# A change to a kernel

A Trainium2 kernel in raw Bass. Each change is traced through the code before it is run; then its result is given, and at the end why.

## The inputs

From the reference program:

~~~python
D_MODEL = 2048
BATCH = 1
SEQ = 512
DEPTH = 1
DEC_BATCH = 8
DEC_SEQ = 8
PAST_LEN = 2048
PAGE_SIZE = 128
N_HEADS = 8
QK_NOPE_DIM = 128
QK_ROPE_DIM = 64
V_HEAD_DIM = 128
Q_RANK = 512
KV_RANK = 256
MLA_WIDTH = N_HEADS * V_HEAD_DIM
MLA_SCALE = (QK_NOPE_DIM + QK_ROPE_DIM) ** -0.5
ROPE_THETA = 10000.0
Q_BLOCK = 128
POOL_GROUPS = 4
POOL_WINDOWS = (2, 4, 8, 16)
POOL_GROUP_DIM = 128
POOL_WIDTH = POOL_GROUPS * POOL_GROUP_DIM
POOL_STATE_LEN = 15
MEM_TOKENS = 256
MEM_HEADS = 4
MEM_HEAD_DIM = 128
MEM_WIDTH = MEM_HEADS * MEM_HEAD_DIM
D_MIX = MLA_WIDTH + POOL_WIDTH + MEM_WIDTH
D_IN = Q_RANK + KV_RANK + QK_ROPE_DIM + POOL_WIDTH + MEM_WIDTH + D_MIX
SPLIT_POINTS = (Q_RANK, Q_RANK + KV_RANK, Q_RANK + KV_RANK + QK_ROPE_DIM,
                Q_RANK + KV_RANK + QK_ROPE_DIM + POOL_WIDTH,
                Q_RANK + KV_RANK + QK_ROPE_DIM + POOL_WIDTH + MEM_WIDTH)
RMS_EPS = 1e-6
kernel_name = "hymba_mla_pool_memory_decode_step"
~~~

The reference program's inputs, by name, type and shape:

~~~text
x_prompt: float32 [1, 512, 2048]
x_sample: float32 [8, 8, 2048]
mem_prompt: float32 [1, 256, 2048]
cache_ckv: float32 [1, 160, 128, 256]
cache_krope: float32 [1, 160, 128, 64]
page_table: int32 [8, 16]
state_pool: float32 [1, 8, 15, 512]
cache_mem_k: float32 [1, 8, 256, 4, 128]
cache_mem_v: float32 [1, 8, 256, 4, 128]
attn_norm: float32 [1, 2048]
mem_norm: float32 [1, 2048]
w_in: float32 [1, 2048, 3904]
q_a_norm: float32 [1, 512]
w_q_b: float32 [1, 512, 8, 192]
kv_a_norm: float32 [1, 256]
w_k_b: float32 [1, 256, 8, 128]
w_v_b: float32 [1, 256, 8, 128]
w_pool: float32 [1, 4, 128, 128]
pool_scale: float32 [1, 512]
w_mem_kv: float32 [1, 2048, 1024]
w_out: float32 [1, 2048, 2048]
final_norm: float32 [2048]
~~~

## The kernel

This version passes the check below. Parts that the changes do not touch are left out, as marked.

~~~python
import math
from contextlib import ExitStack
import numpy as np
import concourse.bass as bass
from concourse import mybir
F32 = mybir.dt.float32
F32R = mybir.dt.float32r
I32 = mybir.dt.int32
ALU = mybir.AluOpType
ACT = mybir.ActivationFunctionType
AX = mybir.AxisListType.X
P = 128
D = 2048
SEQ = 512
DB, DS = 8, 8
NS = DB * DS
T = SEQ + NS
# ... lines 18 to 20 left out
PAST, PAGE = 2048, 128
NPAGE = PAST // PAGE
NH, NOPE, ROPE, DV = 8, 128, 64, 128
QR, KVR = 512, 256
KV = KVR + ROPE
SCALE = (NOPE + ROPE) ** -0.5
# ... lines 27 to 45 left out
def f32(ap):
    return ap.bitcast(F32)
# ... lines 48 to 59 left out
def place(nc, below, name, shape, dtype=F32):
    with nc.sbuf_tensor(f"{name}_below", [P, max(below, 4) // 4], F32):
        if below:
            with nc.sbuf_tensor(name, shape, dtype) as one:
                return one
    with nc.sbuf_tensor(name, shape, dtype) as one:
        return one
class Map:
    def __init__(self, nc, start):
        self.nc, self.at = nc, start
    def __call__(self, name, shape, dtype=F32):
        one = place(self.nc, self.at, name, shape, dtype)
        self.at += 4 * math.prod(shape[1:])
        return one
# ... lines 74 to 76 left out
    def sem(self, name):
        one = self.held.enter_context(self.nc.semaphore(name))
        self.used.append(one)
        return one
# ... lines 81 to 84 left out
        for one in self.old_used:
# ... lines 86 to 113 left out
    before = u - (HI if u < FIRST + SPL else SPL)
# ... lines 115 to 135 left out
FIRST_X, WARM = 2 * P, 12
ROUND_ROWS = ((1, 2), (3, 4), (), (5,), (6,), (), (), ())
def front_stage(nc, a, s):
    with ExitStack() as ctx:
        sem = s.sem
        xraw, xhi, xlo, gx = s.xraw, s.xhi, s.xlo, s.gx
        at = Map(nc, 0)
# ... lines 143 to 152 left out
        at = Map(nc, mem)
# ... lines 154 to 163 left out
        def by_seq(ap):
            return ap[:, UPAD + SEQ:ULEN].rearrange("p (b t) -> p b t", t=UEXT)
# ... lines 166 to 168 left out
        x_hi, m_hi, m_lo, gx_in, gx0_in, kv_raw = sem("p_xhi"), sem("p_mhi"), sem("p_mlo"), sem("p_gmem"), sem("p_gx"), sem("p_kvraw")
        m_chain, m_root, evac, evac_v, ident = sem("p_mchain"), sem("p_mroot"), sem("p_evac"), sem("p_evac_v"), sem("p_ident")
        tab, xn = sem("p_tables"), [sem("p_xn0"), sem("p_xn1")]
        x_lo, sq, chain, root = sem("p_xlo"), sem("p_sq"), sem("p_chain"), sem("p_root")
# ... lines 173 to 175 left out
        tail, tail_sb, st_in = sem("p_tail"), sem("p_tail_sb"), sem("p_state_in")
        x0_hi, x0_lo = sem("p_x0hi"), sem("p_x0lo")
# ... lines 178 to 192 left out
        with nc.Block() as block:
# ... lines 194 to 301 left out
            def _(act):
# ... lines 303 to 328 left out
                for c, (k0, k1) in enumerate(X_CHUNKS):
                    act.wait_ge(xt_landed[c], 16)
                    for k in range(k0, k1):
                        if k == 1:
# ... lines 333 to 341 stand in the diff
                            load_row(k - 12)
                        if k % KV_K == KV_K - 1 or k == KD - 1:
                            act.wait_ge(x_hi, k + 1)
                            part = unit_rows(k // KV_K)
                            act.activation(xs[:, part, 0:NS], f32(xhi[:, part, SEQ:T]), ACT.Copy).then_inc(xs_hi, 1)
# ... lines 347 to 396 left out
            def _(dve):
                n = [0]
                def link(ins):
                    n[0] += 1
                    ins.then_inc(chain, 1)
                    dve.wait_ge(chain, n[0])
# ... lines 403 to 408 left out
                dve.tensor_tensor(s.wlo[:, 0, 0:KV], s.wraw[:, 0, 0:KV], f32(hi_slot(s, 0)[:, 0:KV]), ALU.subtract).then_inc(w0_lo, 1)
                for k in range(KD):
                    if k == 1:
# ... lines 412 to 418 stand in the diff
                                                 in1=f32(xhi[:, k, cols]), op0=ALU.mult, op1=ALU.subtract).then_inc(lo_done, 1)
                    if k % KV_K == KV_K - 1 or k == KD - 1:
                        dve.wait_ge(x_lo, k + 1)
                        part = unit_rows(k // KV_K)
                        dve.tensor_copy(xs[:, part, NS:2 * NS], f32(xlo[:, part, SEQ:T])).then_inc(xs_lo, 1)
                def memory(k):
                    dve.wait_ge(m_hi, k + 1)
                    dve.scalar_tensor_tensor(out=mlo[:, k, :], in0=mraw[:, k, :], scalar=gmem[:, k:k + 1],
                                             in1=f32(mhi[:, k, :]), op0=ALU.mult, op1=ALU.subtract).then_inc(m_lo, 1)
                    split_lo(dve, s, mem_unit(k), mem_unit(k) + 1)
                def u_evac(g):
# ... lines 430 to 436 left out
                    dve.tensor_tensor(by_seq(U[:, g, :])[:, :, STATE:UEXT],
                                      acc[:, 1, SEQ - TH:TH].rearrange("p (b t) -> p b t", t=DS),
                                      rbc[:, 1, SEQ - TH:TH].rearrange("p (b t) -> p b t", t=DS), ALU.mult).then_inc(u_ready, 1)
                    dve.tensor_tensor(us[:, g, :], acc[:, 1, SEQ - TH:TH], rbc[:, 1, SEQ - TH:TH], ALU.mult).then_inc(u_ready, 1)
                for i in range(MIXED):
                    memory(2 * i)
                    if i == 2:
                        dve.wait_ge(root, 2)
                        rsqrt(dve, link, rx[:, 1, :], rx[:, 2, :], rx[:, 7, :], rx[:, 3, :])
# ... lines 446 to 456 stand in the diff
                        dve.wait_ge(kv_low, 1)
                        dve.tensor_tensor(s.kvn[0:NS, 4, :], kv_bank(4)[0:NS], th[0:NS, 0:KV], ALU.add).then_inc(kv_raw, 1)
                        for r in range(4):
                            dve.tensor_copy(s.kvn[:, r, :], kv_bank(r)).then_inc(kv_raw, 1)
# ... lines 461 to 533 left out
            def _(pe):
                def latents(u):
                    w = [[v[:, KV * kk:KV * kk + KV] for v in split_pair(s, u)] for kk in range(KV_K)]
                    for kk, k in enumerate(kv_rows(u)):
                        if k == 0:
                            pe.wait_ge(w0_hi, 1)
# ... lines 540 to 552 stand in the diff
                    for kk, k in enumerate(kv_rows(u)):
                        pe.matmul(kv_bank(4), xs[:, k, :], w[kk][0], start=k == 0, stop=False)
                        last = pe.matmul(kv_bank(4), xs[:, k, :], w[kk][1], start=False, stop=k == KD - 1)
                    last.then_inc(s.w_used, 1)
                def memory(k):
                    u = mem_unit(k)
                    pe.wait_ge(m_lo, k + 1)
                    wait_split(pe, s, u)
                    w = split_pair(s, u)
                    for i in range(2):
                        x = (mhi[:, k, P * i:P * i + P], mlo[:, k, P * i:P * i + P])
                        if k == 0 and i == 1:
                            pe.wait_ge(kv_raw, 1)
                        for j in range(2):
                            last = product(pe, m_acc(i, j), x, [v[:, MW * j:MW * j + MW] for v in w], k == 0, k == KD - 1)
                    last.then_inc(s.w_used, 1)
# ... lines 569 to 641 left out
PW = 2 * KVR + PAGE
KW = PW - KVR
KRING, VRING, HRING = 3, 3, 2
VLAG = 5
STEPS = 4 * DB + 6
KEYS = PAST + NS
HEAD_W = 6 * P
DENSE = 4 * (2 * TH + GT * T + T + RAW * SLOT + SPL * SLOT + KD * T + KD)
# ... lines 650 to 665 stand in the diff
        mx, st = at("s_max", [P, 8]), at("s_stat", [P, 8])
        kr_raw = at.at
        kraw = at("k_raw", [P, KRING, 4, KW])
        kr = at("kr_hl", [P, 2, 512], F32R)
        kth = at("kt_hi", [P, HRING, 2, 512], F32R)
        v_raw = at.at
# ... lines 672 to 689 stand in the diff
        assert at.at <= v_raw
        s.early = DENSE + kr_raw, DENSE + at.at
        at = Map(nc, kr_raw)
        s.wqr_lo = at("wqr_lo", [P, 4, NH * ROPE], F32R)
        at.at = kr_raw + 8 * NH * ROPE * 4
        s.wvb_lo, s.wqk_lo = at("wvb_lo", [P, 2, NH * DV], F32R), at("wqk_lo", [P, 2, HEAD_W], F32R)
        ps = lambda n, sh: ctx.enter_context(nc.psum_tensor(n, sh, F32))
# ... lines 697 to 702 stand in the diff
        qn_ps, qn_sb, lat_ps, lat_hi, lat_lo = sem("q_qnp"), sem("q_qns"), sem("q_latp"), sem("q_lathi"), sem("q_latlo")
        rope_ps, roped, qrt_ps, qrt_hi, qrt_lo = sem("q_ropep"), sem("q_roped"), sem("q_qrtp"), sem("q_qrthi"), sem("q_qrtlo")
        kt_ps, kt_sb, vs_done = sem("q_ktp"), sem("q_kts"), sem("q_vs")
        s.middle_sums = z[:, (2 * FEATS - 1) % 3, 0:TH]
        half, z_out, bent, gated = sem("f_half"), sem("f_zout"), sem("f_bent"), sem("f_gated")
# ... lines 708 to 714 stand in the diff
        pv, o_low, o_sb, ot_ps, ot_sb = sem("s_pv"), sem("s_olow"), sem("s_osb"), sem("s_otps"), sem("s_otsb")
        def by_seq(ap, par):
            return ap.rearrange("p (h b t) -> p b h t", h=NH, b=DB)[:, par::2, :, :]
# ... lines 718 to 723 stand in the diff
        def keys_t(t, n):
            return t[:, n % KRING, :, 0:KVR].rearrange("p j (c k) -> p j c k", c=2)
        def key_rope(t, n):
            return t[:, n % KRING, :, KVR:KW]
        def gate_slot(j):
            return (j - GATE[0] + GR) % GT
        with nc.Block() as block:
            @block.sync
            def _(sp):
# ... lines 733 to 775 left out
                refill(8, QPARTS)
                for n in range(STEPS):
                    if n + KRING < QUADS:
                        load_keys(n + KRING)
# ... lines 780 to 786 stand in the diff
                        sp.wait_ge(sc_ps, QUADS)
                        sp.dma_start(s.wqr[:], a["w_qr"]).then_inc(wqr_in, 16)
                        sp.dma_start(s.wvb[:], a["w_vb"]).then_inc(s.wvb_in, 16)
                        for h in range(2):
                            sp.dma_start(s.wqk[:, h, :], a["w_qk"][h]).then_inc(s.wqk_in[h], 16)
# ... lines 792 to 797 stand in the diff
                    for p in range(p0, p1):
                        if p % 2:
                            u = FIRST + p // 2 + SPL
                            split_hi(act, s, min(u, UNITS), min(u + 1, UNITS))
                def fill(p0, p1):
                    for p in range(p0, p1):
                        fill_units(p, p + 1)
                        fill_gates(p, p + 1)
# ... lines 806 to 825 left out
                def exps(b, part):
                    at = mine(b, 0)
                    e = sc[at, 1024 * part:(1024, KEYS)[part]]
                    act.activation(e, e, ACT.Exp, bias=st[at, 1:2], scale=SCALE, accum_out=st[at, 2 + part:3 + part]).then_inc(exped, 1)
                act.activation(sq[:, 0:3, new], s.zq[:, 0:3, new], ACT.Square).then_inc(squared, 1)
                act.activation(sq[:, 0:3, old], s.zq[:, 0:3, old], ACT.Square).then_inc(squared, 1)
# ... lines 832 to 851 stand in the diff
                fill(9, QPARTS)
                for n in range(STEPS):
# ... lines 854 to 856 left out
                    if n < QUADS:
                        act.wait_ge(sc_ps, n + 1)
# ... lines 859 to 867 stand in the diff
                    fill(p0, min(p0 + 1, p1))
                    if n == STEPS - 3:
                        act.wait_ge(wqr_in, 16)
                        act.activation(s.wqr_hi[:], s.wqr[:], ACT.Copy).then_inc(wqr_done, 1)
                    if q == 0 and 2 <= b <= DB + 1:
# ... lines 873 to 875 left out
                        act.activation(ol[:], p_o[NS:2 * NS, 0:KVR], ACT.Copy).then_inc(o_low, 1)
                    if q == 0 and 1 <= b <= DB:
                        act.wait_ge(pa_ps, b)
                        act.activation(pt[:, 0:8, 0:NS], p_p[:].rearrange("p (g r) -> p g r", g=8), ACT.Copy).then_inc(pt_hi, 1)
                    if q == 1 and 1 <= b <= DB:
                        act.wait_ge(pb_ps, b)
# ... lines 882 to 888 stand in the diff
                    m = n - VLAG + 1
# ... lines 890 to 897 left out
            def _(dve):
                n = [0]
                def link(ins):
                    n[0] += 1
                    ins.then_inc(chain, 1)
                    dve.wait_ge(chain, n[0])
                t = [0]
                def tlink(ins):
                    t[0] += 1
                    ins.then_inc(tchain, 1)
                    dve.wait_ge(tchain, t[0])
                def fill_sums(p0, p1):
                    for p in range(p0, p1):
                        j, hf = FRONT + p // 4, p % 2
                        if p % 4 == 1 and p >= 4 and j - 1 in GATE:
                            q = j - 1 - GATE[0]
                            g = gt[:, gate_slot(j - 1), :]
                            dve.wait_ge(bent, q + 1)
                            dve.scalar_tensor_tensor(out=g, in0=th[:], scalar=1.0, in1=g, op0=ALU.add, op1=ALU.mult).then_inc(gated, 1)
                        if p % 4 >= 2 and p < PARTS - 1:
                            if hf:
                                dve.wait_ge(s.w_used, FIRST + p // 2 + 1)
                            else:
                                dve.wait_ge(half, p // 4 + 1)
                            acc = z[:, (2 * j + hf) % 3, 0:TH]
                            if j in GATE:
                                q = j - GATE[0] + GR
                                if hf == 0:
                                    dve.wait_ge(s.spilled[q % GT], 16 * (q // GT))
                                dve.scalar_tensor_tensor(out=gt[:, q % GT, TH * hf:TH * hf + TH], in0=acc, scalar=0.5, in1=rbc[:, hf, :],
                                                         op0=ALU.mult, op1=ALU.mult).then_inc(z_out, 1)
                            else:
                                dve.tensor_tensor(s.qm[:, j - QM[0], TH * hf:TH * hf + TH], acc, rbc[:, hf, :], ALU.mult).then_inc(z_out, 1)
                def fill_units(p0, p1):
                    for p in range(p0, p1):
                        if p % 2:
                            u = FIRST + p // 2 + SPL
                            split_lo(dve, s, min(u, UNITS), min(u + 1, UNITS))
                def fill(p0, p1):
                    for p in range(p0, p1):
                        fill_sums(p, p + 1)
                        fill_units(p, p + 1)
                def keys_lo(n):
# ... lines 941 to 944 left out
                    dve.tensor_tensor(keys_t(klo, n), keys_t(kraw, n),
                                      f32(kth[:, n % 2, :, :]).rearrange("p c (j k) -> p j c k", j=4), ALU.subtract).then_inc(kt_lo, 1)
                def values_lo(m):
                    dve.wait_ge(v_hi, m + 1)
                    dve.tensor_tensor(vlo[:, m % VRING, :, :], vraw[:, m % VRING, :, :], f32(vh[:, m % HRING, :, :]),
                                      ALU.subtract).then_inc(v_lo, 1)
                dve.wait_ge(s.w_used, FIRST)
# ... lines 952 to 958 stand in the diff
                    dve.wait_ge(pre, 1)
                    dve.tensor_tensor(sq[:, 0, cols], sq[:, 0, cols], sq[:, 1, cols], ALU.add).then_inc(pre, 1)
                dve.wait_ge(summed, 1)
                link(dve.tensor_scalar(v[:, new], p_m[:, 0:NS], 1.0 / QR, EPS, ALU.mult, ALU.add))
                dve.wait_ge(rooted, 1)
                link(dve.reciprocal(r[:, new], root[:, new]))
                newton(dve, link, v[:, new], root[:, new], r[:, new])
                dve.wait_ge(tab, 48)
                for k in range(4):
                    dve.scalar_tensor_tensor(out=s.zq[:, k, new], in0=s.zq[:, k, new], scalar=gq[:, k:k + 1], in1=r[:, new],
# ... lines 969 to 979 stand in the diff
                for k in range(4):
# ... lines 981 to 998 stand in the diff
                dve.wait_ge(msk_in, 32)
                for n_ in range(STEPS):
# ... lines 1001 to 1003 left out
                    if n_ < QUADS:
# ... lines 1005 to 1008 left out
                        dve.tensor_tensor_reduce(out=sc[at, 512 * q:512 * q + 512], in0=p_s[at, n_ % 2, :],
                                                 in1=low[at, :], scale=1.0, scalar=-3.0e38, op0=ALU.add, op1=ALU.max,
                                                 accum_out=mx[at, q:q + 1]).then_inc(sc_sb, 1)
                    if q == 3 and b < DB:
                        dve.wait_ge(sc_sb, n_ + 1)
# ... lines 1014 to 1022 stand in the diff
                    p0, p1 = parts_by(n_), parts_by(n_ + 1)
                    if n_:
                        fill_units(min(parts_by(n_ - 1) + 1, p0), p0)
                    fill(p0, min(p0 + 1, p1))
                    if q == 0 and 2 <= b <= DB + 1:
                        dve.wait_ge(o_low, b - 1)
                        dve.wait_ge(inv, b - 1)
                        tlink(dve.tensor_tensor(ol[:], p_o[0:NS, 0:KVR], ol[:], ALU.add))
# ... lines 1031 to 1037 stand in the diff
                        dve.tensor_tensor(pt[:, 0:8, NS:2 * NS], p_p[:].rearrange("p (g r) -> p g r", g=8),
# ... lines 1039 to 1044 stand in the diff
                    if q == 1 and 1 <= b <= DB:
                        dve.wait_ge(pt_hi, 3 * b - 1)
                        dve.tensor_tensor(pt[:, 8:16, NS:2 * NS], p_p[:].rearrange("p (g r) -> p g r", g=8),
                                          f32(pt[:, 8:16, 0:NS]), ALU.subtract).then_inc(pt_lo, 1)
                        e = mine(b - 1, 0)
                        dve.wait_ge(exped, 2 * b)
# ... lines 1051 to 1064 left out
            def _(pe):
                def fill(p0, p1):
                    for p in range(p0, p1):
                        u, hf = FIRST + p // 2, p % 2
                        j, second = FRONT + p // 4, p % 4 >= 2
                        if hf == 0:
                            wait_split(pe, s, u)
                        g = 2 * (p // 4) + hf
                        if not second and g >= 3:
                            pe.wait_ge(z_out, g - 2)
                        w = split_pair(s, u)
                        for kk in range(8):
                            k = kk + 8 * second
                            last = product(pe, z[:, (2 * j + hf) % 3, 0:TH], [x[:, P * kk:P * kk + P] for x in w],
                                           (xhi[:, k, TH * hf:TH * hf + TH], xlo[:, k, TH * hf:TH * hf + TH]), k == 0, k == KD - 1)
                        if hf:
                            last.then_inc(s.w_used, 1)
                        elif second:
                            last.then_inc(half, 1)
# ... lines 1084 to 1093 left out
                pe.wait_ge(normed, 4)
                pe.wait_ge(w_in[0], 16)
                for h in range(NH):
                    for k in range(4):
                        last = pe.matmul(p_o[:, NS * h:NS * h + NS], wqn[:, k, NOPE * h:NOPE * h + NOPE],
# ... lines 1099 to 1108 stand in the diff
                pe.wait_ge(qn_sb, 1)
                pe.wait_ge(kt_sb, 2)
# ... lines 1111 to 1123 left out
                for n in range(STEPS):
                    b, q = divmod(n, 4)
                    p0, p1 = parts_by(n), parts_by(n + 1)
                    if n < QUADS:
# ... lines 1128 to 1132 left out
                        out = p_s[:, n % 2, :]
                        for c in range(2):
                            pe.matmul(out, ql[:, b, c, :], kth[:, n % 2, c, :], start=c == 0, stop=False)
# ... lines 1136 to 1158 stand in the diff
                                                s.ident[mine(b - 1, 0), mine(b - 1, 0)])
                        last.then_inc(pb_ps, 1)
                    m = n - VLAG
                    if 0 <= m < QUADS:
                        if m % 4 == 0:
                            pe.wait_ge(pt_lo, 3 * (m // 4) + 1)
                            if m:
                                pe.wait_ge(o_sb, m // 4)
                        if m % 4 >= 2:
                            pe.wait_ge(pt_lo, 3 * (m // 4) + m % 4)
                        pe.wait_ge(v_lo, m + 1)
                        for j in range(4):
                            g = 4 * (m % 4) + j
# ... lines 1172 to 1185 stand in the diff
                            pe.wait_ge(pt_lo, 3 * (b - 1))
                        for g in range(8):
                            last = pe.transpose(p_p[:, NS * g:NS * g + NS], sc[mine(b - 1, 0), P * g:P * g + P], s.ident[mine(b - 1, 0), mine(b - 1, 0)])
                        last.then_inc(pa_ps, 1)
                    fill(min(p0 + 1, p1), p1)
def rope_heads(dve, link, q, cos, sin, tmp, out, heads, roped):
    q1, q2 = q[:, :, 0:32], q[:, :, 32:64]
    c, sn = over_heads(cos, heads), over_heads(sin, heads)
    link(dve.tensor_tensor(tmp[0], q1, c, ALU.mult))
    link(dve.tensor_tensor(tmp[1], q2, sn, ALU.mult))
    link(dve.tensor_tensor(tmp[2], q1, sn, ALU.mult))
    link(dve.tensor_tensor(tmp[3], q2, c, ALU.mult))
    for o in (0, ROPE):
        dve.tensor_tensor(out[:, :, o:o + 32], tmp[0], tmp[1], ALU.subtract).then_inc(roped, 1)
        dve.tensor_tensor(out[:, :, o + 32:o + 64], tmp[2], tmp[3], ALU.add).then_inc(roped, 1)
# ... lines 1201 to 1225 left out
        at = lambda off, name, shape, dtype=F32R: place(nc, off, name, shape, dtype)
# ... lines 1227 to 1237 left out
        more = TT * 512 + D + 512
# ... lines 1239 to 1242 left out
def attention_stage(nc, a, s):
    with ExitStack() as ctx:
        sem = s.sem
        W = HEAD_W
        wr, wl = s.wqk, s.wqk_lo
        at = Map(nc, 0)
# ... lines 1249 to 1258 left out
        msk = at("causal", [P, SEQ])
# ... lines 1260 to 1262 left out
        at = Map(nc, s.early[1])
        operands = at.at
# ... lines 1265 to 1269 left out
        at = Map(nc, operands)
        qmh, qml = at("qm_hi", [P, MH, SEQ], F32R), s.qm_lo
        kmh, kml = at("km_hi", [P, MH, MT], F32R), at("km_lo", [P, MH, MT], F32R)
        at = Map(nc, s.early[0])
# ... lines 1274 to 1276 left out
        at = Map(nc, 0)
        qp, pp = at("q_pad", [P, 16 * QROW]), at("p_pad", [P, 2, 4 * MROW])
        gp, od = s.gp, s.od
        ps = lambda n, sh: ctx.enter_context(nc.psum_tensor(n, sh, F32))
        p_t, p_s, p_qk, p_o = ps("pa_t", [P, 2, 512]), ps("pa_s", [P, 3, 512]), ps("pa_qk", [P, 2, 512]), ps("pa_o", [P, 512])
        qm_out = sem("o_qmout")
        tab, msk_in, w_in = sem("o_tab"), sem("o_msk"), s.wqk_in
# ... lines 1284 to 1290 left out
        sc_ps, nmax, exped, inv, scaled = sem("a_scps"), sem("a_nmax"), sem("a_exp"), sem("a_inv"), sem("a_scaled")
# ... lines 1292 to 1376 left out
        with nc.Block() as block:
# ... lines 1378 to 1688 left out
            def _(dve):
# ... lines 1690 to 1744 left out
                def rope_low(i):
# ... lines 1746 to 1755 left out
                def maxima(h, i):
# ... lines 1757 to 1760 left out
                    dve.tensor_tensor_reduce(out=p_rows(h, i), in0=sc_rows(i, n), in1=msk[:, SEQ - n:SEQ],
                                             scale=-SCALE, scalar=3.0e38, op0=ALU.add, op1=ALU.min,
# ... lines 1763 to 1777 left out
                def link(ins):
                    n_chain[0] += 1
                    ins.then_inc(g_chain, 1)
                    dve.wait_ge(g_chain, n_chain[0])
# ... lines 1782 to 1794 left out
                def m_divide(n):
                    dve.wait_ge(m_exp, 4 * n + 4)
                    dve.reciprocal(mst[:, n % 2, 3, :], mst[:, n % 2, 2, :]).then_inc(m_inv, 1)
                    dve.wait_ge(m_inv, n + 1)
                    for i in range(4):
                        dve.tensor_scalar(m_probs(n)[:, i, :], m_probs(n)[:, i, :], mst[:, n % 2, 3, i:i + 1], None, ALU.mult).then_inc(m_div, 1)
# ... lines 1801 to 1890 left out
                turned(LASTH, 0)
# ... lines 1892 to 1899 stand in the diff
                m_turned(0)
                m_divide(1)
# ... lines 1902 to 1979 left out
            def _(pe):
# ... lines 1981 to 2031 left out
                def scores(h, i):
# ... lines 2033 to 2130 left out
                def g_value(g, b):
                    if b == 0:
                        pe.wait_ge(gt_hi, 2 * g + 2)
                        if g:
                            pe.wait_ge(gd_sb, g)
                    pe.wait_ge(u_in[4 + b], 16 * g + 16)
                    for m in range(2):
                        last = pe.matmul(p_d, pp[:, m, P * b:P * b + P], unit(8 * g + 4 + b)[:, MW * m:MW * m + MW],
                                         start=b == 0 and m == 0, stop=b == 3 and m == 1)
                    last.then_inc(u_used, 1)
# ... lines 2141 to 2233 left out
                turn(LASTH, 0)
                turn(LASTH, 1)
# ... lines 2236 to 2243 stand in the diff
                g_value(0, 2)
                m_value(0)
# ... lines 2246 to 2287 left out
        sem = s.sem
# ... lines 2289 to 2295 left out
        s.ident, s.ones = sb("ident", [P, P]), sb("ones", [P, P])
        s.xraw, s.xlo = place(nc, 0, "x_raw", [P, KD, T]), place(nc, 0, "x_lo", [P, KD, T], F32R)
# ... lines 2298 to 2400 left out
~~~

## The check

Each version is built for the chip and then run in the instruction-level simulator with its race detector on. The run must end, and the outputs must be finite and agree with the reference within bounds. A version can fail by a data race, a semaphore race, a deadlock, NaN or inf, wrong values, a read of memory that it has not written, or a refusal by the build. The simulator fills memory that was never written with NaN and refuses most reads of bytes that still belong to an earlier tile. The race detector takes semaphore waits and drains, with what follows from them, as order. Queue order serves between TensorE's matmuls and transposes, except in the row-tile case below; on another engine it does not order a compute instruction's write after an earlier compute instruction's read, whatever the distance. It also counts as data races, when nothing orders them, two engines on one PSUM bank and 32-partition quadrant, reads included; two matmuls from different row tiles of one tiling mode into one bank and quadrant; and two Pool instructions in which different Q7 cores both read or both write the same 16 partitions, the cores being counted from each operand's start partition. A wait on an engine's compute instruction covers its earlier compute instructions. Most reads of SBUF or PSUM bytes last written under another tensor's name are refused, padding included.

## Change 1, to the kernel above

~~~diff
--- before.py
+++ after.py
@@ -333,9 +333,9 @@
                             split_hi(act, s, 0, 1, KV)
                         elif k and k % KV_K == 0:
                             split_hi(act, s, k // KV_K, k // KV_K + 1)
-                        if k == 0:
-                            act.activation(xhi[:, 0, 0:FIRST_X], xraw[:, 0, 0:FIRST_X], ACT.Identity, scale=gx[:, 0:1]).then_inc(x0_hi, 1)
-                            act.activation(xhi[:, 0, FIRST_X:T], xraw[:, 0, FIRST_X:T], ACT.Identity, scale=gx[:, 0:1]).then_inc(x_hi, 1)
+                        if k < 2:
+                            act.activation(xhi[:, k, 0:FIRST_X], xraw[:, k, 0:FIRST_X], ACT.Identity, scale=gx[:, k:k + 1]).then_inc(x0_hi, 1)
+                            act.activation(xhi[:, k, FIRST_X:T], xraw[:, k, FIRST_X:T], ACT.Identity, scale=gx[:, k:k + 1]).then_inc(x_hi, 1)
                         else:
                             act.activation(xhi[:, k, :], xraw[:, k, :], ACT.Identity, scale=gx[:, k:k + 1]).then_inc(x_hi, 1)
                         if k in (12, 13):
@@ -412,7 +412,7 @@
                         split_lo(dve, s, 0, 1, KV)
                     elif k and k % KV_K == 0:
                         split_lo(dve, s, k // KV_K, k // KV_K + 1)
-                    parts = ((slice(0, FIRST_X), x0_hi, x0_lo), (slice(FIRST_X, T), x_hi, x_lo)) if k == 0 else ((slice(0, T), x_hi, x_lo),)
+                    parts = ((slice(0, FIRST_X), x0_hi, x0_lo), (slice(FIRST_X, T), x_hi, x_lo)) if k < 2 else ((slice(0, T), x_hi, x_lo),)
                     for cols, hi_done, lo_done in parts:
                         dve.wait_ge(hi_done, k + 1)
                         dve.scalar_tensor_tensor(out=xlo[:, k, cols], in0=xraw[:, k, cols], scalar=gx[:, k:k + 1],
@@ -446,11 +446,12 @@
                         dve.wait_ge(ident, 3)
                         for r in range(TT):
                             dve.tensor_scalar(wide[:, P * r:P * r + P], s.ident[:], rx[:, 3, r:r + 1], None, ALU.mult).then_inc(diag, 1)
+                    memory(2 * i + 1)
+                    if i == 2:
                         dve.wait_ge(kv_raw, TT)
                         for r in range(TT):
                             m = rows(r)
                             dve.tensor_scalar(s.kvn[0:m, r, :], s.kvn[0:m, r, :], rx[0:m, 3, r:r + 1], None, ALU.mult).then_inc(kv_z, 1)
-                    memory(2 * i + 1)
                     if i == 0:
                         dve.wait_ge(prep, 2)
                         dve.wait_ge(s.w_used, KV_UNITS)
@@ -540,13 +541,13 @@
                             pe.wait_ge(w0_lo, 1)
                         else:
                             wait_split(pe, s, u)
-                        if k:
+                        if k < 2:
+                            pe.wait_ge(x0_lo, k + 1)
+                        else:
                             pe.wait_ge(x_lo, k + 1)
-                        else:
-                            pe.wait_ge(x0_lo, 1)
                         for i in range(4):
-                            if k == 0 and P * i == FIRST_X:
-                                pe.wait_ge(x_lo, 1)
+                            if k < 2 and P * i == FIRST_X:
+                                pe.wait_ge(x_lo, k + 1)
                             product(pe, kv_bank(i), (xhi[:, k, P * i:P * i + P], xlo[:, k, P * i:P * i + P]), w[kk], k == 0, k == KD - 1)
                     pe.wait_ge(xs_hi, u + 1)
                     pe.wait_ge(xs_lo, u + 1)
@@ -650,16 +651,18 @@
 FIRST = BASE + 2 * FRONT
 QPARTS = 12
 PARTS = 4 * (FEATS - FRONT)
+LONG = (6, 14, 22, 30)
+assert QPARTS + STEPS + len(range(0, STEPS, 4)) + len(LONG) == PARTS
 def parts_by(n):
-    return QPARTS + (PARTS - QPARTS) * n // STEPS
+    return QPARTS + sum(1 + (m % 4 == 0 or m in LONG) for m in range(n))
 def middle_stage(nc, a, s):
     with ExitStack() as ctx:
         sem = s.sem
         xhi, xlo, rbc, gt, th = s.xhi, s.xlo, s.rbc, s.gt, s.th
         at = Map(nc, 0)
         ql, qrs = at("q_lat", [P, DB, 2, 2 * NS], F32R), at("q_rope", [P, DB, 2 * NS], F32R)
-        ckt_s, krt_s = at("ckt_s", [P, 2 * NS]), at("krt_s", [ROPE, NS])
-        vs_hi, vs_lo = at("vs_hi", [NS, KVR], F32R), at("vs_lo", [NS, KVR], F32R)
+        ckt_s, krt_s = at("ckt_s", [P, 2 * NS]), at("krt_s", [P, NS])
+        vs_hi, vs_lo = at("vs_hi", [P, KVR], F32R), at("vs_lo", [P, KVR], F32R)
         pages = at("pages", [1, DB * NPAGE], I32)
         msk = at("new_mask", [P, 2 * NS - DS])
         gq, cs, sn = at("g_q", [P, 4]), at("cos_s", [NS, 32]), at("sin_s", [NS, 32])
@@ -672,18 +675,23 @@
         vraw = at("v_raw", [P, VRING, 4, KVR])
         vh = at("v_hi", [P, HRING, 4, KVR], F32R)
         low = at("s_low", [P, 512])
-        sc = at("scores", [P, KEYS])
+        sc = at("scores", [P, KEYS + NS])
         pt = at("probs_t", [P, NPAGE + 1, 2 * NS], F32R)
         ol, inv_s = at("o_lat", [NS, KVR]), at("s_inv", [NS, 8])
-        ttmp = at("tail_tmp", [P, NS])
+        tails = s.zq[:, :, SEQ:T]
         klo = place(nc, kr_raw, "k_lo", [P, KRING, 4, KW], F32R)
         vlo = place(nc, v_raw, "v_lo", [P, VRING, 4, KVR], F32R)
         at = Map(nc, kr_raw + 2 * 4 * 4 * KW)
         sq, v, root, r = at("zq_sq", [P, 4, T]), at("qv", [P, T]), at("qroot", [P, T]), at("qr", [P, T])
         rt = place(nc, kr_raw + 2 * 4 * 4 * KW, "rope_tmp", [NS, 4, NH * 32])
+        zs, wqrh = at("zq_s", [P, 4, 2 * NS], F32R), place(nc, kr_raw + 2 * 4 * 4 * KW, "wqr_h", [P, 4, NH * ROPE], F32R)
+        rsum = place(nc, kr_raw + 2 * 4 * 4 * KW + 4 * 4 * NH * 32, "rope_sum", [NS, NH * ROPE])
         at = Map(nc, v_raw)
         wqn, wqr, wkt = at("wqn", [P, 4, NH * NOPE]), at("wqr", [P, 4, NH * ROPE]), at("wkt", [P, NH, KVR])
+        wqrl = place(nc, v_raw + 4 * 4 * NH * NOPE, "wqr_l", [P, 4, NH * ROPE], F32R)
         qn, qrt = at("qn_s", [P, NH * NS]), at("qr_tok", [NS, NH, 2 * ROPE])
+        at = Map(nc, v_raw)
+        qraw, rraw = at("q_raw", [P, 2, DB // 2, 2 * NS]), at("qr_raw", [P, DB // 2, 2 * NS])
         at = Map(nc, kr_raw)
         s.wqr, s.wqr_hi, s.wvb, s.wqk = (at("wqr_p", [P, 4, NH * ROPE]), at("wqr_hi", [P, 4, NH * ROPE], F32R),
                                          at("wvb_p", [P, 2, NH * DV]), at("wqk_raw", [P, 2, HEAD_W]))
@@ -697,6 +705,8 @@
         z, p_s, p_p, p_o, p_m = ps("z3", [P, 3, 512]), ps("ps_s", [P, 2, 512]), ps("ps_p", [P, 512]), ps("ps_o", [P, 512]), ps("ps_m", [P, 512])
         w_in, tab, pg_in, msk_in = [sem(f"q_w{i}") for i in range(3)], sem("q_tab"), sem("q_pages"), sem("s_mask")
         new, old = slice(SEQ, T), slice(0, SEQ)
+        zeros = sem("s_zeros")
+        rope_hi, rope_lo, rope_low = sem("q_ropehi"), sem("q_ropelo"), sem("q_ropelow")
         squared, summed, chain, rooted, normed = sem("q_sq"), sem("q_sum"), sem("q_chain"), sem("q_root"), sem("q_norm")
         zq_out = sem("q_zqout")
         varied, pre_new, pre_old = sem("q_var"), sem("q_prenew"), sem("q_preold")
@@ -708,7 +718,7 @@
         k_in, v_in = [sem(f"s_kin{i}") for i in range(KRING)], [sem(f"s_vin{i}") for i in range(VRING)]
         kt_hi, kt_lo, kr_lo, v_hi, v_lo = sem("s_kthi"), sem("s_ktlo"), sem("s_krlo"), sem("s_vhi"), sem("s_vlo")
         sc_ps, sc_low, sc_sb = sem("s_scps"), sem("s_sclow"), sem("s_scsb")
-        tail_ps, tail_low, tail_sb, tchain, exped = sem("s_tailps"), sem("s_taillow"), sem("s_tailsb"), sem("s_chain"), sem("s_exp")
+        tail_ps, tail_out, tail_sb, tchain, exped = sem("s_tailps"), sem("s_tailout"), sem("s_tailsb"), sem("s_chain"), sem("s_exp")
         nmax, inv = sem("s_nmax"), sem("s_inv")
         wqr_in, wqr_done = sem("o_wqrin"), sem("o_wqr")
         pa_ps, pb_ps, pc_ps, pt_hi, pt_lo = sem("s_paps"), sem("s_pbps"), sem("s_pcps"), sem("s_pthi"), sem("s_ptlo")
@@ -718,6 +728,8 @@
         def hl(ap, part, par):
             lo = NS * (part ^ par)
             return ap[:, par::2, lo:lo + NS].rearrange("p b (h t) -> p b h t", h=NH)
+        def pairs(ap, par):
+            return ap[:, :, NS * par:NS * par + NS].rearrange("p j (h t) -> p j h t", h=NH)
         def mine(b, part):
             lo = NS * ((b % 2) ^ part)
             return slice(lo, lo + NS)
@@ -780,7 +792,7 @@
                     m = n - 2
                     if 0 <= m < QUADS:
                         if m == 0:
-                            sp.wait_ge(sc_ps, 1)
+                            sp.wait_ge(tail_ps, 1)
                         load_values(m)
                     refill(parts_by(n), parts_by(n + 1))
                     if n == QUADS:
@@ -792,6 +804,12 @@
             @block.gpsimd
             def _(pool):
                 s.zero_old(pool)
+                pool.memset(krt_s[ROPE:P, :], 0.0).then_inc(zeros, 1)
+                pool.memset(f32(vs_hi[NS:P, :]), 0.0).then_inc(zeros, 1)
+                pool.memset(f32(vs_lo[NS:P, :]), 0.0).then_inc(zeros, 1)
+                pool.wait_ge(zeros, 3)
+                pool.wait_ge(lat_ps, 1)
+                pool.memset(sc[:, KEYS:KEYS + NS], 0.0).then_inc(zeros, 1)
             @block.scalar
             def _(act):
                 def fill_units(p0, p1):
@@ -832,20 +850,31 @@
                 act.wait_ge(zq_out, 1)
                 act.activation(sq[:, 3, new], s.zq[:, 3, new], ACT.Square).then_inc(squared, 1)
                 act.activation(sq[:, 3, old], s.zq[:, 3, old], ACT.Square).then_inc(squared, 1)
-                act.activation(vs_hi[:], s.kvn[0:NS, 4, 0:KVR], ACT.Copy).then_inc(vs_done, 1)
+                act.activation(vs_hi[0:NS, :], s.kvn[0:NS, 4, 0:KVR], ACT.Copy).then_inc(vs_done, 1)
                 act.wait_ge(chain, 1)
                 act.activation(root[:, new], v[:, new], ACT.Sqrt).then_inc(rooted, 1)
                 act.wait_ge(varied, 1)
                 act.activation(root[:, old], v[:, old], ACT.Sqrt).then_inc(rooted, 1)
-                fill(0, 8)
+                fill(0, 2)
+                act.wait_ge(normed, 4)
+                act.activation(zs[:, :, 0:NS], s.zq[:, :, new], ACT.Copy).then_inc(rope_hi, 1)
+                act.wait_ge(w_in[1], 16)
+                act.wait_ge(summed, 2)
+                act.activation(wqrh[:], wqr[:], ACT.Copy).then_inc(rope_hi, 1)
+                fill(2, 6)
+                act.wait_ge(rope_ps, 1)
+                act.activation(rsum[:], p_p[NS:2 * NS, :], ACT.Copy).then_inc(rope_low, 1)
+                fill(6, 8)
                 act.wait_ge(lat_ps, 1)
                 for c in range(2):
                     for par in range(2):
                         act.activation(hl(ql[:, :, c, :], 0, par), by_seq(p_s[:, c, :], par), ACT.Copy).then_inc(lat_hi, 1)
+                        act.activation(pairs(qraw[:, c, :, :], par), by_seq(p_s[:, c, :], par), ACT.Copy).then_inc(lat_hi, 1)
                 fill(8, 9)
                 act.wait_ge(qrt_ps, 1)
                 for par in range(2):
                     act.activation(hl(qrs[:], 0, par), by_seq(p_m[:], par), ACT.Copy).then_inc(qrt_hi, 1)
+                    act.activation(pairs(rraw[:], par), by_seq(p_m[:], par), ACT.Copy).then_inc(qrt_hi, 1)
                 act.wait_ge(normed, 8)
                 act.wait_ge(roped, 4)
                 keys_hi(0)
@@ -859,9 +888,9 @@
                         if n:
                             act.wait_ge(sc_sb, n)
                         act.activation(low[mine(b, 0), :], p_s[mine(b, 1), n % 2, :], ACT.Copy).then_inc(sc_low, 1)
-                    if q == 0 and b < DB:
-                        act.wait_ge(tail_ps, b + 1)
-                        act.activation(ttmp[mine(b, 0), :], p_m[mine(b, 1), 0:NS], ACT.Copy).then_inc(tail_low, 1)
+                    if n == 0:
+                        act.wait_ge(tail_ps, 1)
+                        act.activation(tails[:], p_m[:, 0:DB // 2 * NS].rearrange("p (j k) -> p j k", k=NS), ACT.Copy).then_inc(tail_out, 1)
                     p0, p1 = parts_by(n), parts_by(n + 1)
                     if n:
                         fill_units(min(parts_by(n - 1) + 1, p0), p0)
@@ -882,7 +911,7 @@
                         act.activation(pt[:, 8:16, 0:NS], p_p[:].rearrange("p (g r) -> p g r", g=8), ACT.Copy).then_inc(pt_hi, 1)
                     if q == 2 and 1 <= b <= DB:
                         act.wait_ge(pc_ps, b)
-                        act.activation(pt[0:NS, 16, 0:NS], p_m[0:NS, NS:2 * NS], ACT.Copy).then_inc(pt_hi, 1)
+                        act.activation(pt[:, 16, 0:NS], p_m[:, NS:2 * NS], ACT.Copy).then_inc(pt_hi, 1)
                     fill_gates(min(p0 + 1, p1), p1)
                     if n == STEPS - 1:
                         fill_units(min(p0 + 1, p1), p1)
@@ -952,7 +981,7 @@
                 dve.tensor_tensor(s.zq[:, 3, :].rearrange("p (a b) -> p a b", a=2), s.front_sums, rbc[:], ALU.mult).then_inc(zq_out, 1)
                 dve.wait_ge(kt_ps, 1)
                 dve.tensor_copy(ckt_s[:], p_s[:, 0, 0:2 * NS]).then_inc(kt_sb, 1)
-                dve.tensor_copy(krt_s[:], p_s[0:ROPE, 0, 2 * NS:3 * NS]).then_inc(kt_sb, 1)
+                dve.tensor_copy(krt_s[0:ROPE, :], p_s[0:ROPE, 0, 2 * NS:3 * NS]).then_inc(kt_sb, 1)
                 for n_, (cols, pre) in enumerate(((new, pre_new), (old, pre_old))):
                     dve.wait_ge(squared, n_ + 3)
                     dve.tensor_tensor(sq[:, 0:2, cols], sq[:, 0:2, cols], sq[:, 2:4, cols], ALU.add).then_inc(pre, 1)
@@ -969,11 +998,17 @@
                                              op0=ALU.mult, op1=ALU.mult).then_inc(normed, 1)
                 dve.wait_ge(summed, 2)
                 dve.tensor_scalar(v[:, old], p_p[:], 1.0 / QR, EPS, ALU.mult, ALU.add).then_inc(varied, 1)
-                fill(0, 4)
+                fill(0, 3)
+                fill_sums(3, 4)
+                dve.wait_ge(rope_hi, 1)
+                dve.tensor_tensor(zs[:, :, NS:2 * NS], s.zq[:, :, new], f32(zs[:, :, 0:NS]), ALU.subtract).then_inc(rope_lo, 1)
+                dve.wait_ge(rope_hi, 2)
+                dve.tensor_tensor(wqrl[:], wqr[:], f32(wqrh[:]), ALU.subtract).then_inc(rope_lo, 1)
+                fill_units(3, 4)
                 dve.wait_ge(qn_ps, 1)
                 dve.tensor_copy(qn[:], p_o[:]).then_inc(qn_sb, 1)
                 dve.wait_ge(vs_done, 1)
-                dve.tensor_tensor(vs_lo[:], s.kvn[0:NS, 4, 0:KVR], f32(vs_hi[:]), ALU.subtract).then_inc(vs_done, 1)
+                dve.tensor_tensor(vs_lo[0:NS, :], s.kvn[0:NS, 4, 0:KVR], f32(vs_hi[0:NS, :]), ALU.subtract).then_inc(vs_done, 1)
                 dve.wait_ge(rooted, 2)
                 link(dve.reciprocal(r[:, old], root[:, old]))
                 newton(dve, link, v[:, old], root[:, old], r[:, old])
@@ -981,18 +1016,19 @@
                     dve.scalar_tensor_tensor(out=s.zq[:, k, old], in0=s.zq[:, k, old], scalar=gq[:, k:k + 1], in1=r[:, old],
                                              op0=ALU.mult, op1=ALU.mult).then_inc(normed, 1)
                 fill(4, 6)
-                dve.wait_ge(rope_ps, 1)
-                rope_heads(dve, link, p_p[0:NS, :].rearrange("p (h c) -> p h c", h=NH), cs[:], sn[:],
+                dve.wait_ge(rope_low, 1)
+                link(dve.tensor_tensor(rsum[:], p_p[0:NS, :], rsum[:], ALU.add))
+                rope_heads(dve, link, rsum[:].rearrange("p (h c) -> p h c", h=NH), cs[:], sn[:],
                            [rt[:, j, :].rearrange("p (h c) -> p h c", h=NH) for j in range(4)], qrt[:], NH, roped)
                 fill(6, 8)
                 for c in range(2):
                     for par in range(2):
-                        dve.wait_ge(lat_hi, 2 * c + 2)
-                        dve.tensor_tensor(hl(ql[:, :, c, :], 1, par), by_seq(p_s[:, c, :], par), f32(hl(ql[:, :, c, :], 0, par)),
+                        dve.wait_ge(lat_hi, 4 * c + 2 * par + 2)
+                        dve.tensor_tensor(hl(ql[:, :, c, :], 1, par), pairs(qraw[:, c, :, :], par), f32(hl(ql[:, :, c, :], 0, par)),
                                           ALU.subtract).then_inc(lat_lo, 1)
                 for par in range(2):
-                    dve.wait_ge(qrt_hi, 2)
-                    dve.tensor_tensor(hl(qrs[:], 1, par), by_seq(p_m[:], par), f32(hl(qrs[:], 0, par)), ALU.subtract).then_inc(qrt_lo, 1)
+                    dve.wait_ge(qrt_hi, 2 * par + 2)
+                    dve.tensor_tensor(hl(qrs[:], 1, par), pairs(rraw[:], par), f32(hl(qrs[:], 0, par)), ALU.subtract).then_inc(qrt_lo, 1)
                 fill(8, 9)
                 keys_lo(0)
                 fill(9, QPARTS)
@@ -1014,9 +1050,8 @@
                         tlink(dve.reduce_max(st[at, 0:1], mx[at, 0:5], AX))
                         dve.tensor_scalar(st[at, 1:2], st[at, 0:1], -SCALE, None, ALU.mult).then_inc(nmax, 1)
                     if q == 0 and b < DB:
-                        dve.wait_ge(tail_low, b + 1)
-                        tlink(dve.tensor_tensor(ttmp[at, :], p_m[at, 0:NS], ttmp[at, :], ALU.add))
-                        dve.tensor_tensor_reduce(out=sc[at, PAST:KEYS], in0=ttmp[at, :], in1=msk[at, NS - DS - DS * b:2 * NS - DS - DS * b],
+                        dve.wait_ge(tail_out, 1)
+                        dve.tensor_tensor_reduce(out=sc[at, PAST:KEYS], in0=tails[at, b // 2, :], in1=msk[at, NS - DS - DS * b:2 * NS - DS - DS * b],
                                                  scale=1.0, scalar=-3.0e38, op0=ALU.add, op1=ALU.max,
                                                  accum_out=mx[at, 4:5]).then_inc(tail_sb, 1)
                         dve.wait_ge(tail_sb, b + 1)
@@ -1031,7 +1066,7 @@
                         dve.tensor_scalar(ol[:], ol[:], inv_s[:, b % 2:b % 2 + 1], None, ALU.mult).then_inc(o_sb, 1)
                     if q == 2 and 1 <= b <= DB:
                         dve.wait_ge(pt_hi, 3 * b)
-                        dve.tensor_tensor(pt[0:NS, 16, NS:2 * NS], p_m[0:NS, NS:2 * NS], f32(pt[0:NS, 16, 0:NS]),
+                        dve.tensor_tensor(pt[:, 16, NS:2 * NS], p_m[:, NS:2 * NS], f32(pt[:, 16, 0:NS]),
                                           ALU.subtract).then_inc(pt_lo, 1)
                     if q == 0 and 1 <= b <= DB:
                         dve.wait_ge(pt_hi, 3 * b - 2)
@@ -1039,6 +1074,8 @@
                                           f32(pt[:, 0:8, 0:NS]), ALU.subtract).then_inc(pt_lo, 1)
                     if q == 1 and 2 <= b <= DB + 1:
                         dve.wait_ge(ot_ps, b - 1)
+                        if b <= DB:
+                            dve.wait_ge(pc_ps, b)
                         for c in range(2):
                             dve.tensor_copy(s.olt[:, c, :, b - 2, :],
                                             p_m[:, NS * (2 + c):NS * (3 + c)].rearrange("p (h t) -> p h t", h=NH)).then_inc(ot_sb, 1)
@@ -1099,10 +1136,11 @@
                                          s.zq[:, k, SEQ:T], start=k == 0, stop=k == 3)
                 last.then_inc(qn_ps, 1)
                 fill(4, 6)
-                pe.wait_ge(w_in[1], 16)
+                pe.wait_ge(rope_lo, 2)
                 pe.wait_ge(varied, 1)
                 for k in range(4):
-                    last = pe.matmul(p_p[0:NS, :], s.zq[:, k, SEQ:T], wqr[:, k, :], start=k == 0, stop=k == 3)
+                    pe.matmul(p_p[:], zs[:, k, :], wqrh[:, k, :], start=k == 0, stop=False)
+                    last = pe.matmul(p_p[:], zs[:, k, :], wqrl[:, k, :], start=False, stop=k == 3)
                 last.then_inc(rope_ps, 1)
                 fill(6, 8)
                 pe.wait_ge(w_in[2], 16)
@@ -1136,23 +1174,28 @@
                             pe.matmul(out.rearrange("p (j k) -> p j k", j=4), ql[:, b, c, :],
                                       klo[:, n % KRING, :, P * c:P * c + P], start=False, stop=False)
                         pe.matmul(out, qrs[:, b, :], kr[:, n % 2, :], start=False, stop=True).then_inc(sc_ps, 1)
-                    if q == 0 and b < DB:
-                        if b >= 2:
-                            pe.wait_ge(pt_lo, 3 * (b - 1))
+                    if n == 0:
+                        pe.wait_ge(zeros, 1)
+                        for j in range(DB // 2):
+                            out = p_m[:, NS * j:NS * j + NS]
+                            for c in range(2):
+                                pe.matmul(out, qraw[:, c, j, :], ckt_s[:, NS * c:NS * c + NS], start=c == 0, stop=False)
+                            last = pe.matmul(out, rraw[:, j, :], krt_s[:], start=False, stop=True)
+                        last.then_inc(tail_ps, 1)
+                    fill(p0, min(p0 + 1, p1))
+                    if q == 1 and 2 <= b <= DB + 1:
+                        pe.wait_ge(o_sb, b - 1)
                         if b >= 3:
                             pe.wait_ge(ot_sb, 2 * (b - 2))
-                        for c in range(2):
-                            pe.matmul(p_m[:, 0:NS], f32(ql[:, b, c, :]), ckt_s[:, NS * c:NS * c + NS], start=c == 0, stop=False)
-                        pe.matmul(p_m[:, 0:NS], f32(qrs[0:ROPE, b, :]), krt_s[:], start=False, stop=True).then_inc(tail_ps, 1)
-                    fill(p0, min(p0 + 1, p1))
-                    if q == 1 and 1 <= b < DB:
-                        pe.wait_ge(tail_sb, b + 1)
-                    if q == 1 and 2 <= b <= DB + 1:
-                        pe.wait_ge(o_sb, b - 1)
                         for c in range(2):
                             last = pe.transpose(p_m[:, NS * (2 + c):NS * (3 + c)], ol[:, P * c:P * c + P], s.ident[0:NS, 0:NS])
                         last.then_inc(ot_ps, 1)
                     if q == 1 and 1 <= b <= DB:
+                        if b == 1:
+                            pe.wait_ge(tail_out, 1)
+                            pe.wait_ge(zeros, 4)
+                        pe.transpose(p_m[:, NS:2 * NS], sc[mine(b - 1, 0), PAST:PAST + P],
+                                     s.ident[mine(b - 1, 0), mine(b - 1, 0)]).then_inc(pc_ps, 1)
                         pe.wait_ge(pt_lo, 3 * b - 2)
                         for g in range(8):
                             last = pe.transpose(p_p[:, NS * g:NS * g + NS], sc[mine(b - 1, 0), P * (8 + g):P * (9 + g)],
@@ -1172,14 +1215,10 @@
                             pe.matmul(p_o[:, 0:KVR], pt[:, g, :], vh[:, m % HRING, j, :], start=g == 0, stop=False)
                             last = pe.matmul(p_o[:, 0:KVR], pt[:, g, :], vlo[:, m % VRING, j, :], start=False, stop=False)
                         if m % 4 == 3:
-                            pe.matmul(p_o[:, 0:KVR], pt[0:NS, 16, :], vs_hi[:], start=False, stop=False)
-                            last = pe.matmul(p_o[:, 0:KVR], pt[0:NS, 16, :], vs_lo[:], start=False, stop=True)
+                            pe.wait_ge(zeros, 3)
+                            pe.matmul(p_o[:, 0:KVR], pt[:, 16, :], vs_hi[:], start=False, stop=False)
+                            last = pe.matmul(p_o[:, 0:KVR], pt[:, 16, :], vs_lo[:], start=False, stop=True)
                         last.then_inc(pv, 1)
-                    if q == 2 and 1 <= b <= DB:
-                        if b >= 2:
-                            pe.wait_ge(ot_sb, 2 * (b - 1))
-                        pe.transpose(p_m[0:NS, NS:2 * NS], sc[mine(b - 1, 0), PAST:KEYS],
-                                     s.ident[mine(b - 1, 0), mine(b - 1, 0)]).then_inc(pc_ps, 1)
                     if q == 0 and 1 <= b <= DB:
                         pe.wait_ge(exped, 2 * b)
                         if b >= 2:
@@ -1892,8 +1931,8 @@
                 turned(LASTH, 1)
                 m_maxima(0)
                 turned(LASTH, 2)
+                m_divide(0)
                 gate(LASTH)
-                m_divide(0)
                 dve.wait_ge(zeroed, 1)
                 out_low(0)
                 m_maxima(1)
@@ -2236,8 +2275,8 @@
                 g_turn(0)
                 m_score(0)
                 turn(LASTH, 2)
+                g_value(0, 0)
                 values(LASTH)
-                g_value(0, 0)
                 m_score(1)
                 m_turn(0)
                 g_value(0, 1)
~~~

### Trace

1. Hunks in order.
- Front ACT, DVE, PE: the `FIRST_X` split of xhi/xlo extends to k<2 (x0_hi, x0_lo, x_hi, x_lo). `memory(2i+1)` moves ahead of the kvn scaling.
- `parts_by` is redefined, with an assert.
- krt_s, vs_hi and vs_lo grow to P partitions, and sc grows by NS columns. `tails` aliases `s.zq[:, :, SEQ:T]`.
- New tensors: zs, wqrh, rsum, wqrl, qraw, rraw. New semaphores: zeros, rope_hi, rope_lo, rope_low, tail_out.
- SP: the first value load waits on tail_ps. Pool: four memsets.
- ACT: zs and wqrh copies, rsum, qraw, rraw, the tails copy, pt row 16 on all partitions.
- DVE: low parts, rope from rsum, tail from tails, a pc_ps wait.
- PE: split rope matmul, all tails at n==0, pc transpose moved to q==1, full-height pv tail.
- Attention: two swaps on DVE and PE.

2. Front split. ACT increments x0_hi and x_hi once each for k=0 and k=1, so the waits at k+1 hold. DVE does the same for x0_lo and x_lo. PE waits `x0_lo, k + 1` for columns below 256 and `x_lo, k + 1` at i=2. ACT's xs copies at the end of a unit wait `x_hi, k + 1`. If k=1 were a unit end, that wait is on ACT's later instruction and covers the earlier one. The counts agree.

3. The assert. STEPS=38, `range(0,38,4)` has 10 entries and LONG has 4, so the sum is 12+38+10+4=64. PARTS=4*(FEATS−FRONT) is 64 when FEATS−FRONT=16. The two constants are left out.

4. Addresses, relative to kr_raw. KW=640−256=384, so B=kr_raw+12288 is the start of kraw slot 2.
- sq occupies B..B+9216; v occupies 9216..11520; root 11520..13824; r 13824..16128; zs 16128..18176.
- wqrh is 4*512*4=8192 bytes at B..B+8192, over sq only.
- rt is 4096 bytes at B..B+4096, inside wqrh.
- rsum is 2048 bytes at B+4096..B+6144, also inside wqrh.
- kraw ends at B+6144, kr at B+10240 and kth at B+18432=v_raw. zs ends at 18176, below v_raw.

5. wqrh overwrites sq. ACT waits `summed, 2` first, which the name and the p_m/p_p readers tie to PE's sums over sq. Those lines are left out. DVE's sq adds precede the normed increments, and ACT waits `normed, 4`. The write is ordered.

6. rsum and rt overwrite wqrh. ACT writes rsum after `rope_ps`, the last PE read of wqrh. DVE's read of wqrh precedes `rope_lo, 2`, which PE waits on. DVE writes rt after `rope_low`. DVE reads p_p only after ACT's read, so the bank is used by one engine at a time.

7. wqrl. wqn takes 4*1024*4=16384 bytes, so wqr starts at v_raw+16384, and `place(nc, v_raw + 4 * 4 * NH * NOPE, "wqr_l", ...)` is the same address. The line `dve.tensor_tensor(wqrl[:], wqr[:], f32(wqrh[:]), subtract)` therefore works exactly in place under two names. It reads bytes last written as wqr and then writes them as wqrl. ACT's read of wqr is covered by `rope_hi, 2`. PE now reads only wqrl, and no printed line reads wqr afterwards. The op is a tensor_tensor, which the Trainium skill ("VectorE: DVE Perf Modes") gives no 2-port mode, so element order is safe.

8. zs. ACT writes the high part after `normed, 4`. DVE writes the low part after `rope_hi, 1`, which carries normed 4 and so orders its read of its own zq writes. The product puts hi·(wh+wl) on partitions 0..63 and lo·(wh+wl) on 64..127, and rsum adds them. The values are right. Does keys_hi(0) overwrite kth slot 0 while r is live? It waits `normed, 8` and `roped, 4`, and roped follows rope_ps. That closes it.

9. qraw and rraw. qraw is 2*4*128*4=4096 bytes and rraw is 2048, both over wqn. PE last reads wqn at qn_ps, before lat_ps, which ACT waits on. lat_hi now counts 8. After increment 4c+2par+2, both the hl copy and the pairs copy for (c,par) are done. DVE no longer reads p_s or p_m here, so ACT's later reads do not collide with it. vraw covers the same bytes. SP's first load waits `tail_ps, 1`, which follows PE's reads of qraw and rraw. DVE's reads end at lat_lo and qrt_lo, whose PE waits are left out.

10. Tails at n==0. `qraw[:, c, j, :]` holds sequence 2j in columns 0..63 and sequence 2j+1 in columns 64..127, which matches `tails[at, b // 2, :]` with at=mine(b,0). The four groups in p_m run one after another on disjoint columns, so a later start clears bits and leaves finished data intact. rraw carries the rope twice (o=0 and ROPE), and krt_s rows 64..127 are zero. p_m's earlier reader, ACT, is covered through qrt_lo. ACT writes tails over zq's new columns, whose PE and DVE readers all precede tail_ps. Whether a later stage reads those columns is left out.

11. The zeros semaphore. PE waits `zeros, 1` while Pool issues three memsets back to back, each with an increment. Could different increments meet value 1? All come from one engine, and the check states that a wait on an engine's compute instruction covers its earlier compute instructions, so value 1 is the krt_s memset. The memsets touch different tensors. `zeros, 4` follows Pool's own `zeros, 3`. The sc pad memset waits lat_ps, and wkt previously occupied those bytes; PE's reads of wkt are left out. The first three memsets have no wait beyond `zero_old` and the block boundary, and they write partitions 64..127 only.

12. The moved pc transpose at q==1 writes p_m columns 64..127.
- Its input, sc[mine(b−1), 2048:2176], needs exped 2b. PE waited for that at q==0.
- Previous readers of pc for b−1 are ACT at pt_hi 3(b−1) and DVE at pt_lo 3(b−1). PE waits `pt_lo, 3 * (b - 1)` at q==0 for b≥2, which precedes this.
- For b=1, the ACT read of tails is covered by `tail_out, 1`.
- DVE's olt reads for the previous b are covered by `ot_sb, 2 * (b - 2)` for b≥3.
- DVE's olt reads for this b wait `pc_ps, b`, so they do not overlap the PE write.

13. Who else touches p_m after the pc transpose? ACT at q==2 waits only `pc_ps, b` and reads `p_m[:, NS:2 * NS]` on all quadrants. DVE at q==1 waits `ot_ps, b - 1` and `pc_ps, b`, then reads p_m columns 128..255 on all quadrants. Before the change, the pc transpose waited `ot_sb, 2 * (b - 1)`, so pc_ps came after DVE's olt copies. That wait left with the removed block, and both readers are now released by the same increment.

14. Is there another edge between them? Take b=2: DVE copies at n=9 and ACT reads at n=10. At the start of n=10, ACT waits `sc_sb, 10`, which DVE increments at the top of n_=9, before the olt copies. `sc_ps, 11` needs PE step 10, whose waits (lines 1128 to 1132) are left out. They may include kt_lo for keys 10. DVE's keys_lo call in the loop sits in lines 1001 to 1003, which are also left out but are positioned before the olt copies in step 9. PE's scores for step 10 read klo slot 10, which DVE must write first, so PE must wait on kt_lo 11. The first is `keys_lo(0)` before the loop, which points to keys_lo(n_+1) at the top of step n_. That gives no chain olt copies → kt_lo → sc_ps 11 → ACT.

15. The last trip, b=8. DVE copies at n=33 and ACT reads at n=34, where n≥QUADS and there is no sc_ps wait. ACT's printed waits at step 34 are the fill ones. With parts_by(33)=12+33+9+4=58, step 33 covers part 58 and step 34 covers part 59. `fill(59,60)` runs fill_units and fill_gates, whose waits are left out. DVE does `fill(58,59)` before its olt copies in step 33 and part 59 only in step 34. An ACT wait on z_out from part 59 would order the two readers, but fill_gates is not printed. The value path is also spent: m=n−4=30 at ACT step 34 is placed after the pt copy. No printed line orders ACT's pc read against DVE's olt reads at b=8.

16. Attention swaps. These exchange neighbours whose bodies are partly left out. g_value(0,0) opens p_d before values(LASTH), and p_d's bank is not printed. No printed line shows a fault.

17. Weighing. The build, values and aliases close on the printed lines. The dropped `ot_sb, 2 * (b - 1)` wait leaves ScalarE and VectorE reading one p_m bank and quadrant after the same pc_ps. The Trainium skill ("PSUM — Partial Sum Buffer") counts reads against reads as a collision. No printed edge covers b≤7 or b=8. The forecast is a PSUM bank race there, unless fill_gates supplies the order.

Verdict before the run: it fails with a data race (chance of passing: 42 in 100).

### Result

The version failed with a data race.

~~~text
PsumBankConflict: PSUM bank conflict (core 0): PE WRITE(ps_m) and the earlier PE WRITE(ps_m) both use PSUM bank 7, partitions 0-31, and nothing orders them: the earlier instruction is PE instruction #2433 and engine PE is only synchronized with PE instructions through #2370. PSUM collision: two Tensor Engine matmuls from different row tiles (stationary operands at SBUF partitions 0 and 64, tiling mode 64x128) write the same PSUM bank quadrant (partitions 0-127 and 0-127) without ordering. The PE array runs different row tiles of one tiling mode concurrently; on trn2 this is NRT error 1004 (PSUM_COLLISION) at 4 or more fp32 columns per matmul and silently wrong sums at 1-2 columns.
Prior Instruction I-7606 :  PE Matmult out=[dt.float32@ps_m_set+192:[[512, 128], [1, 64]]] in=[dt.float32@ident_set:[[128, 64], [1, 64]], dt.float32@o_lat_set+128:[[256, 64], [1, 128]]] start_tensor_calc=True stop_tensor_calc=True is_transpose=True tile_size=(64, 128) tile_position=(0, 0)  update:S[s_otps]++1
Current Instruction I-7607 :  PE Matmult out=[dt.float32@ps_m_set+64:[[512, 128], [1, 64]]] in=[dt.float32@ident_set+8256:[[128, 64], [1, 64]], dt.float32@scores_set+141312:[[2176, 64], [1, 128]]] start_tensor_calc=True stop_tensor_calc=True is_transpose=True tile_size=(64, 128) tile_position=(64, 0)  update:S[s_pcps]++1
~~~

## Trying a fix

The earlier instruction is the second `ol` transpose (`o_lat_set+128` into `ps_m_set+192`, row tile 0); the current one is the pc transpose into `ps_m_set+64`. Its input offset 141312 is 64*2176+2048, so `mine(b - 1, 0)` starts at partition 64: b is even, first b=2. Change 1 moved the pc transpose to q==1, directly behind the `ol` transposes, and dropped `ot_sb, 2 * (b - 1)`; queue order does not serve between different row tiles of one tiling mode that write one PSUM bank and quadrant. A repair can put completion of `ot_ps, b - 1` before the pc transpose. Restoring the `ot_sb` wait there would deadlock against DVE's `pc_ps, b`, so PE waits on `ot_ps`. The dropped wait also kept ACT's pc read behind DVE's `s.olt` copies (steps 13 to 15); ACT gets that wait.

~~~diff
--- before.py
+++ after.py
@@ -912,4 +912,6 @@
                     if q == 2 and 1 <= b <= DB:
                         act.wait_ge(pc_ps, b)
+                        if b >= 2:
+                            act.wait_ge(ot_sb, 2 * (b - 1))
                         act.activation(pt[:, 16, 0:NS], p_m[:, NS:2 * NS], ACT.Copy).then_inc(pt_hi, 1)
                     fill_gates(min(p0 + 1, p1), p1)
@@ -1195,4 +1197,6 @@
                             pe.wait_ge(tail_out, 1)
                             pe.wait_ge(zeros, 4)
+                        else:
+                            pe.wait_ge(ot_ps, b - 1)
                         pe.transpose(p_m[:, NS:2 * NS], sc[mine(b - 1, 0), PAST:PAST + P],
                                      s.ident[mine(b - 1, 0), mine(b - 1, 0)]).then_inc(pc_ps, 1)
~~~

For b≥2 the last `ol` transpose has raised `ot_ps` to b-1 before the pc transpose starts. The next `ol` transposes follow `ot_sb`, which DVE raises only after `pc_ps`. ACT's wait counts two copies per trip, ending at 14 for b=8, and DVE makes them one step earlier without needing ACT's later read, so no cycle appears. The remaining risk is a hidden fault in the attention swaps, whose bodies are partly left out. Chance of passing: 74 in 100.

The patched version passed the check.

The pass confirms the cure: for b≥2 `ot_ps, b - 1` puts the `ol` transposes' completion ahead of the pc transpose, which stays at q==1. For even b it gives up the overlap of the two row tiles; for odd b both transposes are on row tile 0, where queue order already serves, so the wait is not needed there. ACT's read now waits for DVE's olt copies. No run tested the patch without the `ot_sb` hunk, so the need for it, which rests partly on left-out lines, is not proven; the patched version was not run on a chip.

## Why change 1 failed

The rule is in the message and in the Trainium skill ("PSUM — Partial Sum Buffer"): different row tiles of one tiling mode must not write one bank and quadrant at once, disjoint columns included, and software must order them. In the passing kernel, `ot_sb, 2 * (b - 1)` did so, since DVE raises it after its wait on `ot_ps`. A chip would be harmed if the two overlap: the skill page reports error 1004 from 4 fp32 columns per matmul. This kernel was not run on a chip.

The trace in hindsight. The verdict was right, by a wrong cause. Step 13 found the dropped `ot_sb, 2 * (b - 1)` wait but followed it to ACT and DVE reading p_m, with b=8 left open in step 15. Step 12 checked the moved transpose against ACT and DVE readers and left out the preceding `ol` transposes on PE.

Step 14's "klo slot 10" is false: the slot is 10 % 3 = 1. Step 15's "ACT's printed waits at step 34 are the fill ones" is false: the printed wait there is `pc_ps, b`, and the fill waits are left out. Step 17's "The build, values and aliases close on the printed lines" is false too: steps 3, 5, 9, 10 and 11 had left parts of the build and the aliases to lines that are not printed.

Steps 3, 5, 9, 10, 11, 14, 15 and 16 rested partly on left-out lines. The runs settle step 3, since the kernel built, and the pass of the patched version shows no fault in step 16's swaps. Whether the b=8 read pair races without the added ACT wait is not run.

To carry over. When a PE transpose or matmul is moved, compare its operand start partition with that of the PE writes before and after it to the same PSUM bank and quadrant; two writes from different row tiles of one tiling mode must be ordered by semaphore waits, direct or through other engines, or by a drain. For a wait dropped in the move, list every pair it ordered, PE against PE included.
